# A change to a kernel

A Trainium2 kernel in raw Bass. Each change is traced through the code before it is run; then its result is given, and at the end why.

## The inputs

From the reference program:

~~~python
D_MODEL = 1024
BATCH = 1
SEQ = 512
DEPTH = 1
DEC_BATCH = 8
DEC_SEQ = 4
PAST_LEN = 2048
PAGE_SIZE = 128
POOL_WINDOWS = (2, 4, 8, 16)
N_POOL_GROUPS = len(POOL_WINDOWS)
POOL_GROUP = D_MODEL // 8
POOL_WIDTH = N_POOL_GROUPS * POOL_GROUP
POOL_BUF = max(POOL_WINDOWS) - 1
N_HEADS = 8
N_KV_HEADS = 2
HEAD_DIM = 64
GROUP = N_HEADS // N_KV_HEADS
Q_WIDTH = N_HEADS * HEAD_DIM
KV_WIDTH = N_KV_HEADS * HEAD_DIM
WINDOW = 128
ROPE_THETA = 10000.0
N_BRANCH = 2
IN_WIDTH = POOL_WIDTH + Q_WIDTH + 2 * KV_WIDTH + N_BRANCH * D_MODEL
D_FF = ((8 * D_MODEL // 3 + 127) // 128) * 128
ALPHA = (2.0 * DEPTH) ** 0.25
BETA = (8.0 * DEPTH) ** -0.25
LN_EPS = 1e-5
NEG_INF = -1e30
kernel_name = "hybrid_pool_swa_macaron_deepnorm_step"
_drawn_inputs = setup_inputs
def setup_inputs(seed: int = 0) -> dict:
    key = jax.random.key(seed)
    ks = jax.random.split(key, 32)
    f32 = jnp.float32
    wb = min(WINDOW, PAST_LEN)
    def nrm(k, shape, scale):
        return jax.random.normal(k, shape, f32) * scale
    L = DEPTH
    return {
        "x_prompt": nrm(ks[0], (BATCH, SEQ, D_MODEL), 1.0),
        "x_sample": nrm(ks[1], (DEC_BATCH, DEC_SEQ, D_MODEL), 1.0),
        "cache_pool_u": nrm(ks[2], (L, DEC_BATCH, POOL_BUF, POOL_WIDTH), 1.0),
        "cache_k_win": nrm(ks[3], (L, DEC_BATCH, wb, N_KV_HEADS, HEAD_DIM), 1.0),
        "cache_v_win": nrm(ks[4], (L, DEC_BATCH, wb, N_KV_HEADS, HEAD_DIM), 1.0),
        "w_in": nrm(ks[5], (L, D_MODEL, IN_WIDTH), D_MODEL ** -0.5),
        "pool_w_grp": nrm(ks[6], (L, N_POOL_GROUPS, POOL_GROUP, POOL_GROUP), POOL_GROUP ** -0.5),
        "pool_scale": 1.0 + nrm(ks[7], (L, POOL_WIDTH), 0.1),
        "attn_sinks": nrm(ks[8], (L, N_HEADS), 0.5),
        "w_pool_out": nrm(ks[9], (L, POOL_WIDTH, D_MODEL), POOL_WIDTH ** -0.5),
        "w_attn_out": nrm(ks[10], (L, Q_WIDTH, D_MODEL), Q_WIDTH ** -0.5),
        "w_out": nrm(ks[11], (L, D_MODEL, D_MODEL), BETA * D_MODEL ** -0.5),
        "ffn1_w1": nrm(ks[12], (L, D_MODEL, D_FF), D_MODEL ** -0.5),
        "ffn1_w3": nrm(ks[13], (L, D_MODEL, D_FF), D_MODEL ** -0.5),
        "ffn1_w2": nrm(ks[14], (L, D_FF, D_MODEL), BETA * D_FF ** -0.5),
        "ffn2_w1": nrm(ks[15], (L, D_MODEL, D_FF), D_MODEL ** -0.5),
        "ffn2_w3": nrm(ks[16], (L, D_MODEL, D_FF), D_MODEL ** -0.5),
        "ffn2_w2": nrm(ks[17], (L, D_FF, D_MODEL), BETA * D_FF ** -0.5),
        "ln1_g": 1.0 + nrm(ks[18], (L, D_MODEL), 0.02),
        "ln1_b": nrm(ks[19], (L, D_MODEL), 0.02),
        "ln2_g": 1.0 + nrm(ks[20], (L, D_MODEL), 0.02),
        "ln2_b": nrm(ks[21], (L, D_MODEL), 0.02),
        "ln3_g": 1.0 + nrm(ks[22], (L, D_MODEL), 0.02),
        "ln3_b": nrm(ks[23], (L, D_MODEL), 0.02),
    }
def setup_inputs(seed=0):
    import zlib
    import numpy as np
    out = dict(_drawn_inputs(seed))
    spreads = {}
    factors = {'attn_sinks': 48.981,
     'ln1_g': 2.865,
     'ln1_b': 2.783,
     'ln2_g': 7.78,
     'ln2_b': 16.409,
     'ln3_g': 22.589,
     'ln3_b': 23.235}
    for name, (base, spread) in spreads.items():
        noise = np.random.default_rng([zlib.crc32(name.encode()), seed]).standard_normal(out[name].shape)
        drawn = base * np.exp(spread * noise) if base else spread * noise
        out[name] = __import__('jax').numpy.asarray(drawn.astype(out[name].dtype))
    for name, factor in factors.items():
        out[name] = (out[name] * factor).astype(out[name].dtype)
    return out
~~~

## The kernel

This version passes the check below. Parts that the changes do not touch are left out, as marked.

~~~python
from contextlib import ExitStack
import numpy as np
import concourse.bass as bass
from concourse import mybir
P = 128
D = 1024
KD = D // P
SEQ = 512
DB, DS = 8, 4
NS = DB * DS
T = SEQ + NS
C = T // 2
PAST = 2048
FF = 2816
KF = FF // P // 2
POOLW = 512
WINDOWS = (2, 4, 8, 16)
NG = len(WINDOWS)
BUF = 15
SEG = BUF + DS
LINE = BUF + SEQ + DB * SEG
H, KV, HD = 8, 2, 64
GQ = H // KV
WIN = 128
NBLK = SEQ // WIN
CTXK = DB * WIN
SKEYS = CTXK + NS
QOFF, KOFF = POOLW, POOLW + H * HD
VOFF, GOFF = KOFF + KV * HD, KOFF + 2 * KV * HD
ALPHA = 2.0 ** 0.25
EPS = 1e-5
THETA = 10000.0
NEG = -1e30
SLOTS = 4
RAWS = 4
LAG = 2
UP, DOWN = 2 * KF, KD
MIX1 = 42
FFN_UNITS = 2 * (UP + DOWN)
MIX_BASE = FFN_UNITS
WO_BASE = MIX_BASE + MIX1
FFN2_BASE = WO_BASE + KD
UNITS = FFN2_BASE + FFN_UNITS
F32 = mybir.dt.float32
F32R = mybir.dt.float32r
ALU = mybir.AluOpType
ACT = mybir.ActivationFunctionType
AX = mybir.AxisListType
U_V, U_K, U_Q, U_GA, U_PA, U_GB = 4, 5, 6, 10, 18, 26
TOK_TILES = [(0, 128, 0), (128, 128, 0), (256, 16, 0), (272, 128, 1), (400, 112, 1), (512, 32, 1)]
STAGES = {1: ["poolctx"], 1.5: ["kctx"], 6: ["uout"], 8: ["vkout"], 9: ["grp0"], 10: ["grp1"], 10.5: ["S0"],
          11.5: ["S1"], 13: ["T0"], 14: ["S2"], 14.5: ["PV0"], 15: ["T1"], 16: ["S3"], 16.5: ["PV1"], 17: ["T2"],
          18: ["PV2"], 19: ["Sa"], 20: ["Sb"], 21: ["T3"], 22.5: ["PV3"], 24: ["Ta"], 25: ["Tb"], 27: ["PVs"]}
POOLED_AT = {7: (3, 2), 8: (1, 0)}
EXP_AT = [11, 12, 14.5, 17, 21]
DIVIDE_AT = [12, 13, 15, 18, 23]
GROUPS = {"grp0": (3, 2), "grp1": (1, 0)}
ROUNDS = [name for step in sorted(STAGES) for name in STAGES[step]]
READS = {"poolctx": NG, "kctx": 2, "uout": 2, "grp0": 4, "grp1": 4, "vkout": 4, "Sa": 3, "Sb": 3, "Ta": 3, "Tb": 3,
         "T0": 2, "PVs": 1}
READS |= {f"S{n}": 4 for n in range(NBLK)} | {f"T{n}": 4 for n in range(1, NBLK)} | {f"PV{n}": 1 for n in range(NBLK)}
def freed(name):
    return sum(READS[r] for r in ROUNDS[:ROUNDS.index(name) + 1])
def freed_before(name):
    return freed(name) - READS[name]
def written(name):
    return ROUNDS.index(name) + 1
def is_proj(m):
    return U_PA <= m < U_GB or m >= U_GB and (m - U_GB) % 2 == 1
def program(nc, a, out):
    ctx = ExitStack()
    with ctx:
        def sb(name, shape, dt=F32, where=None):
            return (where or ctx).enter_context(nc.sbuf_tensor(name, shape, dt))
        def sem(name):
            return ctx.enter_context(nc.semaphore(name))
# ... lines 77 to 92 left out
        soft = sb("soft", [P, 2, 6, H])
        fsum = sb("fsum", [P, 2, C])
        stat = sb("stat", [P, 2, C])
        table = sb("table", [P, 3])
# ... lines 97 to 102 left out
        MAX, NEG_MAX, SINK, SUM, DEN, REC = range(6)
# ... lines 104 to 143 left out
        psum = ctx.enter_context(nc.psum_tensor("psum", [P, 8, 512], F32))
# ... lines 145 to 147 left out
        raw_in = [sem(f"raw_in{i}") for i in range(RAWS)]
        vec_in = sem("vec_in")
        vecs_done = sem("vecs_done")
        mixer_in = sem("mixer_in")
        hi_done = sem("hi_done")
        lo_done = sem("lo_done")
        mm_done = [sem(f"mm_done{c}") for c in range(2)]
        evac = [sem(f"evac{c}") for c in range(2)]
        hid_hi_done = [sem(f"hid_hi_done{c}") for c in range(2)]
        hid_done = [sem(f"hid_done{c}") for c in range(2)]
        y_done = [sem(f"y_done{c}") for c in range(2)]
        fsum_done = [sem(f"fsum_done{c}") for c in range(2)]
        shift_mm = [sem(f"shift_mm{c}") for c in range(2)]
        shift_done = [sem(f"shift_done{c}") for c in range(2)]
        dev_done = [sem(f"dev_done{c}") for c in range(2)]
        sq_done = [sem(f"sq_done{c}") for c in range(2)]
        sqsum_done = [sem(f"sqsum_done{c}") for c in range(2)]
        stats_done = [sem(f"stats_done{c}") for c in range(2)]
        var_done = [sem(f"var_done{c}") for c in range(2)]
        std_done = [sem(f"std_done{c}") for c in range(2)]
        center_done = [sem(f"center_done{c}") for c in range(2)]
        rec_done = [sem(f"rec_done{c}") for c in range(2)]
        norm_done = [sem(f"norm_done{c}") for c in range(2)]
        aff_step = sem("aff_step")
        aff_done = [sem(f"aff_done{c}") for c in range(2)]
        act_ready = [sem(f"act_ready{c}") for c in range(2)]
        turn_done = sem("turn_done")
        turn_read = sem("turn_read")
        in_hi_done = sem("in_hi_done")
        v_step = sem("v_step")
        win_step = sem("win_step")
        win_done = sem("win_done")
        q_new_done = sem("q_new_done")
        z_done = sem("z_done")
        poolz_done = sem("poolz_done")
        m_done = [sem(f"m_done{c}") for c in range(2)]
        att_mm = sem("att_mm")
        att_free = sem("att_free")
        neg_done = sem("neg_done")
        exp_done = sem("exp_done")
        prob_done = sem("prob_done")
        yout_done = sem("yout_done")
        yout_v_done = sem("yout_v_done")
        side_stored = sem("side_stored")
        stored = sem("stored")
        block = ctx.enter_context(nc.Block())
        def tok(c):
            return slice(c * C, c * C + C)
        def unit_kind(u):
            for base in (0, FFN2_BASE):
                if base <= u < base + FFN_UNITS:
                    return KD if (u - base) % (UP + DOWN) < UP else KF
            m = u - MIX_BASE
            return NG if m < MIX1 and is_proj(m) else KD
        def bank_of(u, c):
            if MIX_BASE <= u < FFN2_BASE:
                return 2 * c + u % 2
            return 4 * c + u % ring_of(u)
        def ring_of(u):
            return 2 if MIX_BASE - DOWN <= u < FFN2_BASE or u >= UNITS - DOWN else 4
        def stat_bank(l, c):
            return 7 if c else (2, 4, 2)[l]
        def sq_slot(c, o):
            return 4 * c + (o if o < 4 else 1 + (o - 4) % 3)
        def splits(b, s, upto=DOWN + LAG - 2):
            if b + DOWN not in (MIX_BASE, FFN2_BASE, UNITS):
                return [b + s + 2]
            if b + DOWN == UNITS:
                return [b + s + 2] if s + 2 < DOWN else []
            if s < DOWN:
                return [b + s + 2]
            return [] if s == DOWN else [b + DOWN + 2, b + DOWN + 3][:upto - DOWN - LAG + 3]
        SQ_OPS = KD - 2
        def sq_op(l, o):
            return SQ_OPS * l + max(o - 1, 1)
        def y_before(l):
            return (DOWN, 2 * DOWN, 4 * DOWN)[l]
        @block.sync
        def _(sp):
            def w_tiles(w, k0, kn):
                return w[0, k0 * P:(k0 + kn) * P, :].rearrange("(k p) n -> p k n", p=P)
            def load(slot, src, kn, cols):
                first = kn // 2 if kn <= KD else KD
                sp.dma_start(raw[:, slot, 0:first, :], src[:, 0:first, cols]).then_inc(raw_in[slot], 16)
                dst = raw[:, slot, first:kn, :] if kn <= KD else ext_raw[:, slot, :, :]
                sp.dma_start(dst, src[:, first:kn, cols]).then_inc(raw_in[slot], 16)
            def raw_free(u):
                if not isinstance(u, int) or u >= RAWS:
                    sp.wait_ge(lo_done, u - (RAWS - 1))
# ... lines 237 to 302 left out
        def _(pool):
            pool.wait_ge(x_in[-1], 16)
            for i, name in enumerate(("ln1_g", "ln1_b", "ln2_g", "ln2_b", "ln3_g", "ln3_b")):
                pool.dma_start(p0[i * KD:(i + 1) * KD, 0:P], a[name][0].rearrange("(k p) -> k p", p=P)) \
                    .then_inc(vec_in, 16)
            pool.dma_start(p0[6 * KD:VEC_ROWS, 0:P], a["pool_scale"][0].rearrange("(g p) -> g p", p=P)) \
                .then_inc(vec_in, 16)
            loads = [(mean_w[:, :], a["c_mean"]), (band[:, :], a["c_band"]), (smask[:, :], a["c_smask"]),
                     (sinks[:, :], a["attn_sinks"][0:1, :].broadcast_to([P, H]))]
            for j in range(GQ):
                src = a["attn_sinks"][0:1, :].rearrange("a (k j) -> a j k", j=GQ)[:, j, :]
                loads.append((sinks_s[j * NS:(j + 1) * NS, :], src.broadcast_to([NS, KV])))
            assert len(loads) == CONST_DMAS
            for dst, src in loads:
                pool.dma_start(dst, src, allow_slow_non_contiguous=True).then_inc(consts_in, 16)
            def norm_sums(l, c, o):
                if 1 <= o < KD - 1:
                    pool.wait_ge(y_done[c], y_before(l) + o + 1)
                    if o > 1:
                        pool.wait_ge(fsum_done[c], (KD - 2) * l + o - 1)
                    elif l:
                        pool.wait_ge(stats_done[c], l)
                    if o == 2:
                        pool.wait_ge(shift_mm[c], l + 1)
                    first = y[:, 0, tok(c)] if o == 1 else fsum[:, c, :]
                    pool.tensor_tensor(fsum[:, c, :], first, y[:, o, tok(c)], ALU.add).then_inc(fsum_done[c], 1)
                for k in range(1 if o == 3 else o, o + 1) if 3 <= o < KD - 1 else ():
                    pool.wait_ge(sq_done[c], sq_op(l, k))
                    if k > 1:
                        pool.wait_ge(sqsum_done[c], (KD - 2) * l + k - 1)
                    total = sq[:, 4 * c, :]
                    pool.tensor_tensor(total, total, sq[:, sq_slot(c, k), :], ALU.add).then_inc(sqsum_done[c], 1)
            def all_norm_sums(l):
                for s in range(DOWN + LAG):
                    norm_sums(l, 0, s)
                    norm_sums(l, 1, s - LAG)
            pool.wait_ge(mm_done[0], UP)
            for name, src, n in (("k_win_sample", "cache_k_win", WIN), ("v_win_sample", "cache_v_win", WIN),
                                 ("pool_u_sample", "cache_pool_u", BUF)):
                pool.dma_start(out[name][0, :, 0:n - DS], a[src][0, :, DS:n]).then_inc(side_stored, 16)
            all_norm_sums(0)
            pool.wait_ge(mm_done[0], FFN_UNITS)
            pool.wait_ge(mm_done[1], FFN_UNITS)
            pool.memset(line[:, :, 0:BUF], 0.0).then_inc(win_step, 1)
            pool.dma_start(uctx[0:DB * BUF, :], a["cache_pool_u"][0].rearrange("b t w -> (b t) w")) \
                .then_inc(mixer_in, 16)
            for i in range(2):
                pool.dma_start(kctx[i], a["cache_k_win"][0, 4 * i:4 * i + 4].rearrange("b t h d -> t b (h d)")) \
                    .then_inc(mixer_in, 16)
            pool.dma_start(vctx[:, :, :], a["cache_v_win"][0].rearrange("b t h d -> t b (h d)")).then_inc(mixer_in, 16)
            pool.dma_start(inv_cnt[:, :, :], a["c_inv_cnt"]).then_inc(mixer_in, 16)
            pool.dma_start(cos_sin[:, :, :], a["c_cos_sin"]).then_inc(mixer_in, 16)
            pool.dma_start(grp_w[:, :, :], a["pool_w_grp"][0].rearrange("g c d -> c g d")).then_inc(mixer_in, 16)
            pool.wait_ge(att_free, freed("poolctx"))
            steps = 1
            for n, g in enumerate(reversed(range(NG))):
                for c in range(2):
                    pool.wait_ge(evac[c], MIX_BASE + n + 1)
                pool.wait_ge(win_step, steps)
                if n:
                    pool.wait_ge(win_done, n)
                src = line[:, g, :]
                for i in range(g + 1):
                    sh = 1 << i
                    lo = 2 * sh - 1
                    if i:
                        pool.wait_ge(win_step, steps)
                    dst = wins[:, 2 + n if i == g else i % 2, :]
                    ins = pool.tensor_tensor(dst[:, lo:LINE], src[:, lo:LINE], src[:, lo - sh:LINE - sh], ALU.add)
                    ins.then_inc(win_done if i == g else win_step, 1)
                    steps += i < g
                    src = dst
            pool.wait_ge(att_free, freed("uout"))
            pool.dma_start(out["pool_u_prompt"][0, 0], rows_u[0:BUF, 0, :]).then_inc(side_stored, 16)
            for b in range(DB):
                pool.dma_start(out["pool_u_sample"][0, b, BUF - DS:BUF], rows_u[b * DS:(b + 1) * DS, 1, :]) \
                    .then_inc(side_stored, 16)
            pool.wait_ge(att_free, freed("vkout"))
            for name, row in (("k_win_prompt", rows_k[:, 0, :]), ("v_win_prompt", vN[:, NBLK - 1, :])):
                pool.dma_start(out[name][0, 0].rearrange("t h d -> t (h d)"), row).then_inc(side_stored, 16)
            for name, row in (("k_win_sample", rows_k[0:NS, 1, :]), ("v_win_sample", vN[0:NS, NBLK, :])):
                for b in range(DB):
                    pool.dma_start(out[name][0, b, WIN - DS:WIN].rearrange("t h d -> t (h d)"),
                                   row[b * DS:(b + 1) * DS]).then_inc(side_stored, 16)
            all_norm_sums(1)
            all_norm_sums(2)
        @block.scalar
        def _(act):
            def split(u, kn, at=None):
                s, r = (u if at is None else at) % SLOTS, (u if at is None else at) % RAWS
                act.wait_ge(raw_in[r], u * (32 // RAWS) + (32 - r * (32 // RAWS)))
                if at is not None or u >= SLOTS:
                    act.wait_ge(mm_done[1], u - (SLOTS - 1))
                n = min(kn, KD)
                ins = act.activation(ring_hi[:, s, 0:n, :], raw[:, r, 0:n, :], ACT.Copy)
                if kn > KD:
                    ins = act.activation(ext_hi[:, s, :, :], ext_raw[:, r, :, :], ACT.Copy)
                ins.then_inc(hi_done, 1)
            def norm_beside(l, c, o):
                if o == 2:
                    act.wait_ge(shift_mm[c], l + 1)
                    act.activation(stat[:, c, :], psum[:, stat_bank(l, c), 0:C], ACT.Copy, scale=D / (2.0 * P)) \
                        .then_inc(shift_done[c], 1)
                    if c == 0:
                        act.activation(table[:, l:l + 1], mean_w[:, P:P + 1], ACT.Sqrt)
                if o >= 3:
                    for k in (2, 3) if o == 3 else (o,):
                        act.wait_ge(dev_done[c], sq_op(l, k))
                        x = sq[:, 4 * c:4 * c + 3, :] if k == 2 else sq[:, sq_slot(c, k), :]
                        act.activation(x, x, ACT.Square).then_inc(sq_done[c], 1)
            def norm_std(l, c):
                act.wait_ge(var_done[c], l + 1)
                act.activation(stat[:, c, :], stat[:, c, :], ACT.Sqrt, bias=mean_w[:, P:P + 1]) \
                    .then_inc(std_done[c], 1)
            def norm_affine(l, c):
                for i in range(KD // 2):
                    act.wait_ge(norm_done[c], (KD // 2) * l + i + 1)
                    for o in range(2 * i, 2 * i + 2):
                        ins = act.activation(y[:, o, tok(c)], y[:, o, tok(c)], ACT.Identity,
                                             bias=ln_gb[:, 2 * l + 1, o:o + 1], scale=ln_gb[:, 2 * l, o:o + 1])
                        if l < 2:
                            ins.then_inc(aff_step, 1)
                    if l < 2:
                        act.wait_ge(aff_step, KD * (2 * l + c) + 2 * i + 2)
                        ins = act.activation(act_hi[:, 2 * i:2 * i + 2, tok(c)], y[:, 2 * i:2 * i + 2, tok(c)],
                                             ACT.Copy)
                    ins.then_inc(aff_done[c], 1)
            def through(u, c, func, at=None, scale=1.0):
                act.wait_ge(mm_done[c], u + 1)
                act.wait_ge(evac[c], u)
                act.activation(tmp_a[:, c, :], psum[:, bank_of(u if at is None else at, c), 0:C], func, scale=scale) \
                    .then_inc(evac[c], 1)
            def residual(u, c, n, scale):
                if n:
                    act.wait_ge(y_done[c], n)
                through(u, c, ACT.Copy, scale=scale)
            def ffn(l, base, y_n):
                for half in range(2):
                    b = base + half * (UP + DOWN)
                    def up_step(s, u, kn):
                        if s % 2 == 0 and s < UP:
                            through(u, 0, ACT.Silu, at=b + s)
                        if s % 2 == 0 and s >= LAG:
                            through(u - LAG, 1, ACT.Silu, at=b + s - LAG)
                        if kn:
                            split(u + 2, kn, at=b + s + 2)
                    if y_n:
                        act.wait_ge(y_done[0], y_n)
                        act.wait_ge(y_done[1], y_n)
                    if l == 2 and half == 0:
                        norm_std(1, 1)
                    up_step(0, b, 0)
                    if l == 2 and half == 0:
                        norm_affine(1, 1)
                    with act.Fori(0, 4) as i:
# ... lines 458 to 461 left out
                    b += UP
                    if l == 0 and half == 0:
                        act.wait_ge(turn_done, len(TOK_TILES) + 1)
                        act.activation(vecs[:, :], psum[:, VEC_BANK, 0:VEC_ROWS], ACT.Copy).then_inc(vecs_done, 1)
                    for s in range(DOWN + LAG):
                        if s < DOWN:
                            residual(b + s, 0, y_n + s, 0.5)
                            if half == 1:
                                norm_beside(l, 0, s)
                        if half == 1 and s == DOWN:
                            norm_std(l, 0)
                        if s >= LAG:
                            residual(b + s - LAG, 1, y_n + s - LAG, 0.5)
                            if half == 1:
                                norm_beside(l, 1, s - LAG)
                            if half == 1 and s == DOWN + 1:
                                norm_affine(l, 0)
                            for u in splits(b, s, upto=DOWN + LAG - 1):
                                split(u, unit_kind(u))
                    y_n += DOWN
            for i, (t0, n, _) in enumerate(TOK_TILES):
                act.wait_ge(turn_done, i + 1)
                for h in range(2):
                    ins = act.activation(y[:, 4 * h:4 * h + 4, t0:t0 + n],
                                         psum[:, in_bank(i) + h, 0:4 * n].rearrange("p (o t) -> p o t", o=4), ACT.Copy)
                ins.then_inc(turn_read, 1)
                if i in (2, 5):
                    act.wait_ge(turn_read, i + 1)
                    for k in range(KD // 2):
                        pair = slice(2 * k, 2 * k + 2)
                        act.activation(act_hi[:, pair, tok(i // 3)], y[:, pair, tok(i // 3)], ACT.Copy) \
                            .then_inc(in_hi_done, 1)
                        if k == 0:
# ... lines 495 to 499 left out
            def epilogue(m, c):
                u = MIX_BASE + m
                bank = bank_of(u, c)
                if m < U_V:
                    act.wait_ge(mm_done[c], u + 1)
                    act.wait_ge(evac[c], u)
                    n = C if c == 0 else SEQ - C
                    ins = act.activation(line[:, NG - 1 - m, BUF + c * C:BUF + c * C + n], psum[:, bank, 0:n], ACT.Copy)
                    if c == 1:
                        seg = line[:, NG - 1 - m, BUF + SEQ:LINE].rearrange("p (b s) -> p b s", s=SEG)[:, :, BUF:SEG]
                        act.activation(seg, psum[:, bank, n:C].rearrange("p (b s) -> p b s", s=DS), ACT.Copy)
                        ins = act.activation(u_new[:, NG - 1 - m, :], psum[:, bank, n:C], ACT.Copy)
                    ins.then_inc(evac[c], 1)
                elif m == U_V:
                    act.wait_ge(mm_done[c], u + 1)
                    act.wait_ge(evac[c], u)
                    act.activation(vT[:, tok(c)], psum[:, bank, 0:C], ACT.Copy).then_inc(evac[c], 1)
                elif U_GA <= m < U_PA:
                    act.wait_ge(mm_done[c], u + 1)
                    act.wait_ge(evac[c], u)
                    act.activation(m1[:, m - U_GA, tok(c)], psum[:, bank, 0:C], ACT.Sigmoid).then_inc(evac[c], 1)
                elif m >= U_GB and not is_proj(m):
                    through(u, c, ACT.Sigmoid)
            def copy_out(dst, src):
                act.activation(dst, src, ACT.Copy).then_inc(att_free, 1)
            def att_copies(name):
                act.wait_ge(att_mm, written(name))
# ... lines 527 to 542 left out
                elif name in GROUPS:
                    for i, g in enumerate(GROUPS[name]):
                        prod = psum[:, 4 + 2 * i:6 + 2 * i, 0:C]
                        slot = (NG - 1 - g) % 3
                        if g == 0:
                            act.wait_ge(poolz_done, 1)
                        act.activation(scaled[:, slot, :].rearrange("p (c t) -> p c t", c=2), prod, ACT.Copy,
                                       scale=pscale[:, g:g + 1]).then_inc(att_free, 1)
                        act.activation(pz_hi[:, g, :].rearrange("p (c t) -> p c t", c=2), prod, ACT.Copy,
                                       scale=pscale[:, g:g + 1]).then_inc(att_free, 1)
                elif name in ("Ta", "Tb"):
# ... lines 554 to 560 left out
            def exps(i):
                act.wait_ge(neg_done, i + 1)
                st = soft[:, i % 2]
                if i == NBLK:
                    parts = [(p0[:, kv * SKEYS:(kv + 1) * SKEYS], kv) for kv in range(KV)]
                else:
                    pb = (p0, p1)[i % 2][:, 0:H * 2 * WIN].rearrange("p (h k) -> p h k", h=H)
                    parts = [(pb[:, h, (WIN if i == 0 else 0):2 * WIN], h) for h in range(H)]
                for part, h in parts:
                    act.activation(part, part, ACT.Exp, bias=st[:, NEG_MAX, h:h + 1], accum_out=st[:, SUM, h:h + 1])
                act.activation(st[:, SINK, 0:len(parts)], st[:, SINK, 0:len(parts)], ACT.Exp).then_inc(exp_done, 1)
            def beside(at):
                for name in STAGES.get(at, []):
                    if name in ("poolctx", "kctx", "uout", "vkout", *GROUPS) or name[0] == "T":
                        att_copies(name)
                if at in EXP_AT:
                    exps(EXP_AT.index(at))
# ... lines 578 to 604 left out
            for i, (t0, n, c) in enumerate(TOK_TILES):
# ... lines 606 to 608 left out
                for h in range(1 if c else 2):
                    act.activation(xin[0:n, i, 512 * h:512 * h + 512], psum[0:n, out_bank(i) + h, :], ACT.Copy) \
                        .then_inc(yout_done, 1)
        @block.vector
        def _(dve):
            steps = [0]
            def step(ins):
                ins.then_inc(v_step, 1)
                steps[0] += 1
                dve.wait_ge(v_step, steps[0])
            def split(u, kn, at=None):
                s, r = (u if at is None else at) % SLOTS, (u if at is None else at) % RAWS
                dve.wait_ge(hi_done, u + 1)
                n = min(kn, KD)
                ins = dve.tensor_tensor(ring_lo[:, s, 0:n, :], raw[:, r, 0:n, :], ring_hi[:, s, 0:n, :], ALU.subtract)
                if kn > KD:
                    ins = dve.tensor_tensor(ext_lo[:, s, :, :], ext_raw[:, r, :, :], ext_hi[:, s, :, :], ALU.subtract)
                ins.then_inc(lo_done, 1)
            def hidden(u, c, n, f, at):
# ... lines 628 to 633 left out
                dve.wait_ge(evac[c], u + 1)
                hi = hid_hi[:, f, tok(c)] if isinstance(f, int) else hid_hi[:, bass.ds(f, 1), tok(c)]
                lo = hid_lo[:, f, tok(c)] if isinstance(f, int) else hid_lo[:, bass.ds(f, 1), tok(c)]
                v = tmp_v[:, c, :] if isinstance(f, int) else tmp_v[:, c:c + 1, :]
                dve.tensor_copy(hi, v).then_inc(hid_hi_done[c], 1)
                dve.wait_ge(hid_hi_done[c], n + 1)
                dve.tensor_tensor(lo, v, hi, ALU.subtract).then_inc(hid_done[c], 1)
            def residual(u, c, o, factor):
                dve.wait_ge(evac[c], u + 1)
                dve.scalar_tensor_tensor(out=y[:, o, tok(c)], in0=y[:, o, tok(c)], scalar=factor,
                                         in1=tmp_a[:, c, :], op0=ALU.mult, op1=ALU.add).then_inc(y_done[c], 1)
            def deviation(l, c, o):
                if o < 3:
                    return
                for k in (2, 3) if o == 3 else (o,):
                    dve.wait_ge(y_done[c], y_before(l) + k + 1)
                    if k == 2:
                        dve.wait_ge(shift_done[c], l + 1)
                        if l:
                            dve.wait_ge(stats_done[c], l)
                        dve.tensor_tensor(sq[:, 4 * c:4 * c + 3, :], y[:, 0:3, tok(c)],
                                          stat[:, c:c + 1, :].broadcast_to([P, 3, C]), ALU.subtract) \
                            .then_inc(dev_done[c], 1)
                    else:
                        if k > 3:
                            dve.wait_ge(sqsum_done[c], (KD - 2) * l + k - 3)
                        dve.tensor_tensor(sq[:, sq_slot(c, k), :], y[:, k, tok(c)], stat[:, c, :], ALU.subtract) \
                            .then_inc(dev_done[c], 1)
            def norm_center(l, c):
                dve.wait_ge(stats_done[c], l + 1)
                bank = stat_bank(l, c)
                s = stat[:, c, :]
                step(dve.tensor_tensor(s, psum[:, bank, 0:C], s, ALU.subtract))
                step(dve.tensor_tensor(s, s, s, ALU.mult))
                dve.tensor_tensor(s, psum[:, bank ^ 1, 0:C], s, ALU.subtract).then_inc(var_done[c], 1)
                mean = psum[:, bank:bank + 1, 0:C].broadcast_to([P, 4, C])
                for i in range(2):
                    half = y[:, 4 * i:4 * i + 4, tok(c)]
                    ins = dve.tensor_tensor(half, half, mean, ALU.subtract)
                ins.then_inc(center_done[c], 1)
            def norm_reciprocal(l, c):
                dve.wait_ge(std_done[c], l + 1)
                dve.reciprocal(stat[:, c, :], stat[:, c, :]).then_inc(rec_done[c], 1)
            def norm_scale(l, c):
                dve.wait_ge(center_done[c], l + 1)
                dve.wait_ge(rec_done[c], l + 1)
                r = stat[:, c:c + 1, :].broadcast_to([P, 2, C])
                for i in range(KD // 2 + 1):
                    if i < KD // 2:
                        pair = y[:, 2 * i:2 * i + 2, tok(c)]
                        dve.tensor_tensor(pair, pair, r, ALU.mult).then_inc(norm_done[c], 1)
                    if i and l < 2:
                        dve.wait_ge(aff_done[c], (KD // 2) * l + i)
                        pair = slice(2 * i - 2, 2 * i)
                        dve.tensor_tensor(act_lo[:, pair, tok(c)], y[:, pair, tok(c)], act_hi[:, pair, tok(c)],
                                          ALU.subtract).then_inc(act_ready[c], 1)
            def split_act(c):
                for i in range(KD // 2):
                    dve.wait_ge(in_hi_done, KD // 2 * c + i + 1)
                    hi, v = act_hi[:, 2 * i:2 * i + 2, tok(c)], y[:, 2 * i:2 * i + 2, tok(c)]
                    dve.tensor_tensor(act_lo[:, 2 * i:2 * i + 2, tok(c)], v, hi, ALU.subtract).then_inc(act_ready[c], 1)
                    if i == 0:
                        split(3 * c, KD)
            def ffn(l, base, hid_n):
                for half in range(2):
                    b = base + half * (UP + DOWN)
                    def up_step(s, u, n, kn, f=None):
                        f = s // 2 if f is None else f
                        if s % 2 == 1 and s < UP:
                            hidden(u, 0, n, f, b + s)
                        if s % 2 == 1 and s >= LAG:
                            hidden(u - LAG, 1, n - 1, f - 1, b + s - LAG)
                        if kn:
                            split(u + 2, kn, at=b + s + 2)
                    if l == 2 and half == 0:
                        norm_center(1, 1)
                        split(b + 3, KD)
                        norm_reciprocal(1, 1)
# ... lines 712 to 721 left out
                    for s in range(DOWN + LAG):
                        if s < DOWN:
                            residual(b + s, 0, s, 1.0 if half else ALPHA)
                            if half == 1:
                                deviation(l, 0, s)
                        if half == 1 and s == DOWN:
                            norm_center(l, 0)
                        if s >= LAG:
                            residual(b + s - LAG, 1, s - LAG, 1.0 if half else ALPHA)
                            if half == 1:
                                deviation(l, 1, s - LAG)
                            if half == 1 and s == DOWN:
                                norm_reciprocal(l, 0)
                            if half == 1 and s == DOWN + 1:
                                norm_scale(l, 0)
                            for u in splits(b, s):
# ... lines 738 to 743 left out
            def rotate(u, c, dst):
# ... lines 745 to 747 left out
                x = psum[:, bank_of(u, c), 0:C]
                step(dve.tensor_tensor(tmp_v[:, c, :], x, cos_sin[:, 0, tok(c)], ALU.mult))
                half = HD // 2
                for q in range(0, P, half):
                    to = q + half if q % HD == 0 else q - half
                    ins = dve.tensor_tensor(tmp_r[to:to + half], x[q:q + half, :],
                                            cos_sin[q:q + half, 1, tok(c)], ALU.mult)
                step(ins)
                dve.tensor_tensor(dst, tmp_v[:, c, :], tmp_r, ALU.add).then_inc(evac[c], 1)
            def epilogue(m, c):
                u = MIX_BASE + m
                if m == U_K:
                    rotate(u, c, kT[:, tok(c)])
                elif U_Q <= m < U_GA:
                    rotate(u, c, qT[:, m - U_Q, tok(c)])
                    if m == U_GA - 1 and c == 1:
                        dve.wait_ge(evac[1], u + 1)
                        dve.tensor_copy(q_new[:, :].rearrange("p (j t) -> p j t", j=GQ), qT[:, :, SEQ:T]) \
                            .then_inc(q_new_done, 1)
                elif is_proj(m):
# ... lines 768 to 770 left out
                    if m < U_GB:
                        gate = m1[:, m - U_PA, tok(c)]
                        dve.tensor_tensor(gate, prod, gate, ALU.mult) \
                            .then_inc(evac[c], 1)
# ... lines 775 to 779 left out
                    dve.wait_ge(evac[c], u + 1)
                    step(dve.tensor_tensor(tmp_v[:, c, :], tmp_v[:, c, :], m1[:, o, tok(c)], ALU.add))
                    step(dve.tensor_copy(m_hi[:, o, tok(c)], tmp_v[:, c, :]))
                    dve.tensor_tensor(m_lo[:, o, tok(c)], tmp_v[:, c, :], m_hi[:, o, tok(c)], ALU.subtract) \
                        .then_inc(m_done[c], 1)
            def pooled(g):
# ... lines 786 to 793 left out
                head, tail = slice(BUF, BUF + max(WINDOWS)), slice(BUF + max(WINDOWS), LINE)
                step(dve.tensor_tensor(scratch, total[:, head], inv_cnt[:, g, :], ALU.mult))
                dve.tensor_tensor(line[:, g, head], scratch, line[:, g, head], ALU.subtract)
                dve.scalar_tensor_tensor(out=line[:, g, tail], in0=total[:, tail], scalar=1.0 / WINDOWS[g],
                                         in1=line[:, g, tail], op0=ALU.mult, op1=ALU.subtract).then_inc(z_done, 1)
            def grouped(name):
                dve.wait_ge(z_done, NG)
                for i, g in enumerate(GROUPS[name]):
                    dve.wait_ge(att_free, freed_before(name) + 2 * i + 2)
                    dve.tensor_tensor(pz_lo[:, g, :], scaled[:, (NG - 1 - g) % 3, :], pz_hi[:, g, :], ALU.subtract) \
                        .then_inc(poolz_done, 1)
            def scores(name):
                dve.wait_ge(att_mm, written(name))
                if name in ("Sa", "Sb"):
                    i, kv = NBLK, "ab".index(name[1])
                    if kv == 0:
                        dve.wait_ge(att_mm, written("T2"))
                    for n, (bank, k0, kn) in enumerate(((4, 0, 512), (5, 512, 512), (6, CTXK, NS))):
                        dve.scalar_tensor_tensor(out=p0[:, kv * SKEYS + k0:kv * SKEYS + k0 + kn],
                                                 in0=psum[:, bank, 0:kn], scalar=HD ** -0.5,
                                                 in1=smask[:, k0:k0 + kn], op0=ALU.mult, op1=ALU.add) \
                            .then_inc(att_free, 1)
# ... lines 816 to 818 left out
                else:
# ... lines 820 to 824 left out
                    hn, sink = H, sinks
                    mask = band[:, k0:2 * WIN].rearrange("p (a k) -> p a k", a=1).broadcast_to([P, 2, 2 * WIN - k0])
                    for b in range(4):
                        src = psum[:, 4 + b, :].rearrange("p (h k) -> p h k", h=2)[:, :, k0:2 * WIN]
# ... lines 829 to 831 left out
                st = soft[:, i % 2]
                step(dve.tensor_reduce(st[:, MAX, 0:hn], pb, AX.X, ALU.max))
                step(dve.tensor_tensor(st[:, MAX, 0:hn], st[:, MAX, 0:hn], sink[:, 0:hn], ALU.max))
                dve.tensor_scalar(st[:, NEG_MAX, 0:hn], st[:, MAX, 0:hn], -1.0, None, ALU.mult)
                dve.tensor_tensor(st[:, SINK, 0:hn], sink[:, 0:hn], st[:, MAX, 0:hn], ALU.subtract) \
                    .then_inc(neg_done, 1)
            def divide(i):
# ... lines 839 to 842 left out
                else:
                    k0 = WIN if i == 0 else 0
                    pb = (p0, p1)[i % 2][:, 0:H * 2 * WIN].rearrange("p (h k) -> p h k", h=H)[:, :, k0:2 * WIN]
                    hn = H
                step(dve.tensor_tensor(st[:, DEN, 0:hn], st[:, SUM, 0:hn], st[:, SINK, 0:hn], ALU.add))
                step(dve.reciprocal(st[:, REC, 0:hn], st[:, DEN, 0:hn]))
                for h in range(hn):
                    ins = dve.tensor_scalar(pb[:, h, :], pb[:, h, :], st[:, REC, h:h + 1], None, ALU.mult)
                ins.then_inc(prob_done, 1)
            def attended(name):
                dve.wait_ge(att_mm, written(name))
                if name == "PVs":
                    t0, n = SEQ, NS
                else:
                    t0, n = int(name[2]) * WIN, WIN
                o = psum[:, 4, 0:GQ * n].rearrange("p (j t) -> p j t", j=GQ)
                step(dve.tensor_copy(att_hi[:, :, t0:t0 + n], o))
                dve.tensor_tensor(att_lo[:, :, t0:t0 + n], o, att_hi[:, :, t0:t0 + n], ALU.subtract) \
                    .then_inc(att_free, 1)
            def beside(at):
                for name in STAGES.get(at, []):
                    if name in GROUPS:
                        grouped(name)
                    elif name[0] == "S":
                        scores(name)
                    elif name[0:2] == "PV":
                        attended(name)
                for g in POOLED_AT.get(at, ()):
                    pooled(g)
                if at in DIVIDE_AT:
                    divide(DIVIDE_AT.index(at))
# ... lines 874 to 910 left out
        def _(pe):
            def weights(s, k, hi):
                if k < KD:
                    return (ring_hi if hi else ring_lo)[:, s, k, :]
                return (ext_hi if hi else ext_lo)[:, s, k - KD, :]
# ... lines 916 to 930 left out
            def act_wait(l, c):
                return lambda k: pe.wait_ge(act_ready[c], (KD // 2) * l + k // 2 + 1) if k % 2 == 0 else None
            def shift(l, c):
                pe.wait_ge(fsum_done[c], (KD - 2) * l + 1)
                pe.wait_ge(consts_in, 16 * CONST_DMAS)
                pe.matmul(psum[:, stat_bank(l, c), 0:C], mean_w[:, 0:P], fsum[:, c, :], start=True, stop=True) \
                    .then_inc(shift_mm[c], 1)
            def stats(l, c):
                bank = stat_bank(l, c)
                pe.wait_ge(shift_done[c], l + 1)
                pe.wait_ge(fsum_done[c], (KD - 2) * (l + 1))
                pe.matmul(psum[:, bank, 0:C], mean_w[:, 0:P], fsum[:, c, :], start=True, stop=False)
                pe.wait_ge(sqsum_done[c], (KD - 2) * (l + 1))
                pe.matmul(psum[:, bank ^ 1, 0:C], mean_w[:, 0:P], sq[:, 4 * c, :], start=True, stop=False)
                pe.wait_ge(y_done[c], y_before(l) + KD)
                pe.matmul(psum[:, bank, 0:C], mean_w[:, 0:P], y[:, KD - 1, tok(c)], start=False, stop=True)
                pe.wait_ge(sq_done[c], sq_op(l, KD - 1))
                pe.matmul(psum[:, bank ^ 1, 0:C], mean_w[:, 0:P], sq[:, sq_slot(c, KD - 1), :], start=False,
                          stop=True).then_inc(stats_done[c], 1)
            def ffn(l, base, act_l, hid_n):
                for half in range(2):
                    b = base + half * (UP + DOWN)
                    fresh = half == 0
                    def up(s, u, c):
                        ready = act_wait(act_l, c) if isinstance(u, int) and u == base else None
                        part(u, c, KD, act_hi, act_lo, at=s, ready=ready)
                    def up_static(s, c):
                        part(b + s, c, KD, act_hi, act_lo, ready=act_wait(act_l, c) if fresh and s == 0 else None)
                    if l == 2 and half == 0:
                        pe.wait_ge(evac[1], b - 1)
# ... lines 961 to 982 left out
                    def hid_wait(c):
                        return lambda k: pe.wait_ge(hid_done[c], hid_n + k + 1)
# ... lines 985 to 999 left out
            def turn_in(i):
                t0, n, _ = TOK_TILES[i]
                pe.wait_ge(x_in[i], 16)
                if i >= 3:
                    pe.wait_ge(turn_read, i - 2)
                for o in range(KD):
                    ins = pe.transpose(psum[:, in_bank(i) + o // 4, (o % 4) * n:(o % 4 + 1) * n],
                                       xin[0:n, i, o * P:(o + 1) * P], ident[0:n, 0:n])
                ins.then_inc(turn_done, 1)
            def turn_out(i, t0, n, c):
                if c == 0:
                    pe.wait_ge(evac[i // 2], UNITS)
                if i >= 3:
                    pe.wait_ge(yout_done, 2 * (i - 3) + 2)
                for o in range(KD):
                    if o % 2 == 0:
                        pe.wait_ge(aff_done[c], KD + o // 2 + 1)
                    ins = pe.transpose(psum[0:n, out_bank(i) + o // 4, (o % 4) * P:(o % 4 + 1) * P],
                                       y[:, o, t0:t0 + n], ident[:, :])
                ins.then_inc(turn_done, 1)
# ... lines 1020 to 1116 left out
            def mix_part(m, c):
                u = MIX_BASE + m
                if not is_proj(m):
                    part(u, c, KD, act_hi, act_lo, ready=act_wait(1, c) if m == 0 else None)
                elif m < U_GB:
                    if m == U_PA:
                        pe.wait_ge(poolz_done, NG)
                    part(u, c, NG, pz_hi, pz_lo)
                else:
                    if m == U_GB + 1:
                        pe.wait_ge(att_free, freed("PVs" if c else "PV2"))
                    part(u, c, NG, att_hi, att_lo)
            def beside(at):
                for name in STAGES.get(at, []):
                    attend(name)
# ... lines 1132 to 1139 left out
                def m_wait(c):
                    return lambda k: pe.wait_ge(m_done[c], k + 1)
# ... lines 1142 to 1155 left out
VEC_BANK = (UP + 1) % 4
def in_bank(i):
    return 2 + 2 * (i % 3)
def out_bank(i):
    return 2 * (i % 3)
CONST_DMAS = 4 + GQ
MIXER_DMAS = 7
VEC_DMAS = 7
VEC_ROWS = 6 * KD + NG
SIDE_STORES = 3 + 1 + DB + 2 + 2 * DB
def constants():
    f = np.float32
    tok_pos = np.concatenate([np.arange(SEQ), PAST + np.tile(np.arange(DS), DB)]).astype(f)
# ... lines 1169 to 1183 left out
INS = ["x_prompt", "x_sample", "cache_pool_u", "cache_k_win", "cache_v_win", "w_in", "pool_w_grp", "pool_scale",
       "attn_sinks", "w_pool_out", "w_attn_out", "w_out", "ffn1_w1", "ffn1_w3", "ffn1_w2", "ffn2_w1", "ffn2_w3",
       "ffn2_w2", "ln1_g", "ln1_b", "ln2_g", "ln2_b", "ln3_g", "ln3_b"]
OUTS = {"y_prompt": (1, SEQ, D), "y_sample": (DB, DS, D), "pool_u_prompt": (1, 1, BUF, POOLW),
# ... lines 1188 to 1190 left out
def kernel(**inputs):
    import concourse.bacc as bacc
    from concourse.bass_utils import run_bass_kernel_spmd
    nc = bacc.Bacc("TRN2", target_bir_lowering=False, num_devices=1)
    arrays = {name: np.ascontiguousarray(inputs[name]) for name in INS}
    arrays.update(constants())
    a = {name: nc.dram_tensor(f"in_{name}", v.shape, F32, kind="ExternalInput").ap() for name, v in arrays.items()}
    out = {name: nc.dram_tensor(f"out_{name}", shape, F32, kind="ExternalOutput").ap() for name, shape in OUTS.items()}
    program(nc, a, out)
    r = run_bass_kernel_spmd(nc, [{f"in_{name}": v for name, v in arrays.items()}], core_ids=[0])
    return tuple(r.results[0][f"out_{name}"] for name in OUTS)
~~~

## The check

Each version is built for the chip and then run in the instruction-level simulator with its race detector on. The run must end, and the outputs must be finite and agree with the reference within bounds. A version can fail by a data race, a semaphore race, a deadlock, NaN or inf, wrong values, a read of memory that it has not written, or a refusal by the build. The simulator fills memory that was never written with NaN and refuses most reads of bytes that still belong to an earlier tile.

## Change 1, to the kernel above

~~~diff
--- before.py
+++ after.py
@@ -166,6 +166,8 @@
         var_done = [sem(f"var_done{c}") for c in range(2)]
         std_done = [sem(f"std_done{c}") for c in range(2)]
         center_done = [sem(f"center_done{c}") for c in range(2)]
+        center_done_2 = [sem(f"center_done_2{c}") for c in range(2)]
+        mean_done = [sem(f"mean_done{c}") for c in range(2)]
         rec_done = [sem(f"rec_done{c}") for c in range(2)]
         norm_done = [sem(f"norm_done{c}") for c in range(2)]
         aff_step = sem("aff_step")
@@ -207,6 +209,8 @@
             return 2 if MIX_BASE - DOWN <= u < FFN2_BASE or u >= UNITS - DOWN else 4
         def stat_bank(l, c):
             return 7 if c else (2, 4, 2)[l]
+        def pool_centers(l, c):
+            return (l, c) != (0, 1)
         def sq_slot(c, o):
             return 4 * c + (o if o < 4 else 1 + (o - 4) % 3)
         def splits(b, s, upto=DOWN + LAG - 2):
@@ -321,7 +325,9 @@
                     if o > 1:
                         pool.wait_ge(fsum_done[c], (KD - 2) * l + o - 1)
                     elif l:
-                        pool.wait_ge(stats_done[c], l)
+                        pool.wait_ge(center_done[c], l)
+                        if pool_centers(l - 1, c):
+                            pool.wait_ge(center_done_2[c], (KD // 4) * (l - c))
                     if o == 2:
                         pool.wait_ge(shift_mm[c], l + 1)
                     first = y[:, 0, tok(c)] if o == 1 else fsum[:, c, :]
@@ -332,15 +338,25 @@
                         pool.wait_ge(sqsum_done[c], (KD - 2) * l + k - 1)
                     total = sq[:, 4 * c, :]
                     pool.tensor_tensor(total, total, sq[:, sq_slot(c, k), :], ALU.add).then_inc(sqsum_done[c], 1)
-            def all_norm_sums(l):
+            def norm_center(l, c):
+                pool.wait_ge(mean_done[c], l + 1)
+                for i in range(KD // 4, KD // 2):
+                    pair = y[:, 2 * i:2 * i + 2, tok(c)]
+                    pool.tensor_tensor(pair, pair, fsum[:, c:c + 1, :].broadcast_to([P, 2, C]), ALU.subtract) \
+                        .then_inc(center_done_2[c], 1)
+            def norm(l):
                 for s in range(DOWN + LAG):
                     norm_sums(l, 0, s)
+                    if s == DOWN:
+                        norm_center(l, 0)
                     norm_sums(l, 1, s - LAG)
+                if pool_centers(l, 1):
+                    norm_center(l, 1)
             pool.wait_ge(mm_done[0], UP)
             for name, src, n in (("k_win_sample", "cache_k_win", WIN), ("v_win_sample", "cache_v_win", WIN),
                                  ("pool_u_sample", "cache_pool_u", BUF)):
                 pool.dma_start(out[name][0, :, 0:n - DS], a[src][0, :, DS:n]).then_inc(side_stored, 16)
-            all_norm_sums(0)
+            norm(0)
             pool.wait_ge(mm_done[0], FFN_UNITS)
             pool.wait_ge(mm_done[1], FFN_UNITS)
             pool.memset(line[:, :, 0:BUF], 0.0).then_inc(win_step, 1)
@@ -384,8 +400,8 @@
                 for b in range(DB):
                     pool.dma_start(out[name][0, b, WIN - DS:WIN].rearrange("t h d -> t (h d)"),
                                    row[b * DS:(b + 1) * DS]).then_inc(side_stored, 16)
-            all_norm_sums(1)
-            all_norm_sums(2)
+            norm(1)
+            norm(2)
         @block.scalar
         def _(act):
             def split(u, kn, at=None):
@@ -411,6 +427,8 @@
                         x = sq[:, 4 * c:4 * c + 3, :] if k == 2 else sq[:, sq_slot(c, k), :]
                         act.activation(x, x, ACT.Square).then_inc(sq_done[c], 1)
             def norm_std(l, c):
+                act.wait_ge(stats_done[c], l + 1)
+                act.activation(fsum[:, c, :], psum[:, stat_bank(l, c), 0:C], ACT.Copy).then_inc(mean_done[c], 1)
                 act.wait_ge(var_done[c], l + 1)
                 act.activation(stat[:, c, :], stat[:, c, :], ACT.Sqrt, bias=mean_w[:, P:P + 1]) \
                     .then_inc(std_done[c], 1)
@@ -663,14 +681,13 @@
                 dve.wait_ge(stats_done[c], l + 1)
                 bank = stat_bank(l, c)
                 s = stat[:, c, :]
-                step(dve.tensor_tensor(s, psum[:, bank, 0:C], s, ALU.subtract))
+                dve.wait_ge(mean_done[c], l + 1)
+                step(dve.tensor_tensor(s, fsum[:, c, :], s, ALU.subtract))
                 step(dve.tensor_tensor(s, s, s, ALU.mult))
                 dve.tensor_tensor(s, psum[:, bank ^ 1, 0:C], s, ALU.subtract).then_inc(var_done[c], 1)
-                mean = psum[:, bank:bank + 1, 0:C].broadcast_to([P, 4, C])
-                for i in range(2):
-                    half = y[:, 4 * i:4 * i + 4, tok(c)]
-                    ins = dve.tensor_tensor(half, half, mean, ALU.subtract)
-                ins.then_inc(center_done[c], 1)
+                tiles = y[:, 0:KD // 2 if pool_centers(l, c) else KD, tok(c)]
+                mean = fsum[:, c:c + 1, :].broadcast_to([P, tiles.shape[1], C])
+                dve.tensor_tensor(tiles, tiles, mean, ALU.subtract).then_inc(center_done[c], 1)
             def norm_reciprocal(l, c):
                 dve.wait_ge(std_done[c], l + 1)
                 dve.reciprocal(stat[:, c, :], stat[:, c, :]).then_inc(rec_done[c], 1)
@@ -680,6 +697,8 @@
                 r = stat[:, c:c + 1, :].broadcast_to([P, 2, C])
                 for i in range(KD // 2 + 1):
                     if i < KD // 2:
+                        if i >= KD // 4 and pool_centers(l, c):
+                            dve.wait_ge(center_done_2[c], (KD // 4) * (l - c) + i - KD // 4 + 1)
                         pair = y[:, 2 * i:2 * i + 2, tok(c)]
                         dve.tensor_tensor(pair, pair, r, ALU.mult).then_inc(norm_done[c], 1)
                     if i and l < 2:
~~~

### Trace

1. The hunks, in order.
- New semaphores `center_done_2[c]` and `mean_done[c]`.
- `pool_centers(l, c)` is false only for (0,1).
- Pool `norm_sums` at o==1, l>0: the `stats_done` wait is replaced by `center_done[c] >= l` and `center_done_2[c] >= 2*(l-c)`. It guards `fsum[:, c]`.
- New Pool `norm_center`: waits on `mean_done`, subtracts `fsum[:, c]` from `y` tiles 4:6 and 6:8, and increments `center_done_2`. `norm(l)` places it.
- `all_norm_sums` calls become `norm`.
- ACT `norm_std`: waits on `stats_done`, copies PSUM `stat_bank(l, c)` into `fsum[:, c]`, increments `mean_done`, then waits on `var_done`.
- DVE `norm_center`: waits on `mean_done`, reads the mean from `fsum`, and centres tiles 0:4, or 0:8 for (0,1).
- DVE `norm_scale`: waits on `center_done_2` for i = 2, 3.

2. Legality. Pool's operands are `y` and `fsum`, both SBUF and both starting at partition 0, so no PSUM operand reaches GpSimd. ACT reads PSUM and writes fp32 SBUF. DVE's two SBUF inputs start in quadrant 0. Six banks' use is unchanged, no tensor is added, and four semaphores are added.

3. Counts of `center_done_2`, two per call. For c=0 the totals are 2, 4, 6 after l = 0, 1, 2. For c=1 they are 0, 2, 4.
- `norm_scale` waits for `2*(l-c)+i-1`. (0,0): 1, 2. (1,0): 3, 4. (2,0): 5, 6. (1,1): 1, 2. (2,1): 3, 4. Each value names the pair about to be scaled.
- `norm_sums` waits for `2*(l-c)`. (1,0): 2. (2,0): 4. (2,1): 2. For (1,1) the wait is skipped, and `center_done[1] >= 1` covers all eight tiles there.
- `mean_done[c]` rises once per `norm_std(l, c)`, and both waiters ask for l+1. All counts agree.

4. Can ACT's write of `fsum[:, c]` meet an earlier access? PE reads it in `shift` and in the first matmul of `stats`. The last matmul of `stats` carries `stats_done`, and the Trainium skill (PSUM — Partial Sum Buffer) states that matmuls start and complete in program order. Pool's six sums precede the matmul through `pe.wait_ge(fsum_done[c], (KD - 2) * (l + 1))`. The line `act.wait_ge(stats_done[c], l + 1)` closes both.

5. Who reads the mean before Pool overwrites `fsum` at o==1 of the next norm? DVE's first `step` is waited on at once, and the centring increments `center_done`, which Pool awaits. Pool's own pairs are covered by the `center_done_2` wait. The removed `stats_done >= l` wait is implied by the chain `center_done` ← `mean_done` ← `stats_done`. That wait also guarded nothing in `sq` that DVE's `deviation` does not guard with its own `stats_done` wait.

6. Pool's write of `y` tiles 4..7. Earlier accesses are DVE's residual writes, DVE's deviation reads, Pool's sums and PE's read of `y[:, 7]`.
- Residuals: PE waited for `y_done >= y_before(l)+8`.
- Deviations 4..6: `dev_done` → `sq_done` → `sqsum_done` → PE. Deviation 7 goes through `pe.wait_ge(sq_done[c], sq_op(l, KD - 1))`.
- Pool's sums: `fsum_done`.
All of these end in `stats_done` → `mean_done`, which Pool awaits. DVE's tiles 0:4 are disjoint from Pool's. Later readers pass through the step 3 waits and `norm_done`.

7. PSUM. The mean bank is 2, 4, 2 for c=0 and 7 for c=1. DVE no longer reads it, and DVE reads `bank ^ 1` only after `mean_done`, so ACT and DVE do not share a bank. Must the next PE writer wait for ACT's read? DVE's centring follows `mean_done`, so any later DVE signal still implies that read has finished. The read now ends earlier than the old DVE read did. The PE waits themselves lie in `ffn`, `part`, `attend` and `turn_out`, which are partly left out.

8. New dependency: DVE's `norm_center` now stalls until ACT reaches `norm_std`. Can ACT, before that line, need DVE work that comes after `norm_center`? Take c=0 in `ffn`, half 1, s=8.
- ACT has finished s=7: `residual(b+7, 0)`, `norm_beside(l, 0, 7)`, `residual(b+5, 1, y_n+5)`, `norm_beside(l, 1, 5)`, and `split(b+9)` unless l=2.
- `y_done[1] >= y_n+5` comes from DVE's s=6. `dev_done` for (0,7) and (1,5) come from DVE's s=7.
- `split(b+9)` waits `mm_done[1] >= b+6`, which `residual(b+5, 1)` already required. It also waits for the load, which needs `lo_done >= b+6`. DVE's `split(b+5)` ran at s=3.
- `stats_done[0]` was already awaited by DVE at this point and gated ACT through `var_done`, so ACT's earlier wait adds no new edge.
No cycle forms for c=0 in the FFN.

9. (1,1), at l=2, half 0. DVE's order is `norm_center(1, 1)`, `split(b + 3)`, `norm_reciprocal`. ACT's order is `y_done[0] >= y_n`, `y_done[1] >= y_n`, `norm_std(1, 1)`.
- The `y_done` increments come from norm 1's residuals, which precede the deviations and therefore `norm_center(1, 1)`.
- Do ACT's earlier splits need DVE's `split(b+3)`, which is now behind `mean_done`? ACT's `split(b+3)` needs `lo_done >= b` through `raw_free`, which is unit b-1. It also needs `mm_done[1] >= b`, from units up to b-1. Neither depends on DVE's `split(b+3)`.
- PE's `stats(1, 1)` was already ahead of DVE's `split(b+3)` through the `stats_done` wait.
This place is closed on the printed lines.

10. Pool's order. `norm_center(l, 0)` at s=8 now blocks `norm_sums(l, 1, 6)` until `mean_done[0]`. Does `stats(l, 0)` need that sum?
- It needs only c=0 counters, and Pool finishes its own, `fsum_done[0]` and `sqsum_done[0]`, at s=6.
- Pool's s=6 also runs `norm_sums(l, 1, 4)` and s=7 runs (1,5), before the new wait.
- DVE's `deviation(l, 1, 7)` waits `sqsum_done[1] >= 6l+4`, given at Pool's s=6.
- `stats(l, 1)` needs `norm_sums(l, 1, 6)`. It writes bank 7 after c=1's last down unit, so it is the later of the two. PE's order is left out.

11. Pool's trailing `norm_center(l, 1)`. For l=0 it is skipped, so the mixer loads are not held behind `norm_std(0, 1)`. For l=1 it waits for the start of ACT's `ffn(2)`, and `norm(2)` is needed only in half 1. For l=2 it is Pool's last work. DVE's `norm_scale(l, 0)` at s=9 waits for Pool, which needs only `mean_done[0]`.

12. Values. The mean is an fp32 Copy of the same bank. Each tile is centred once: 0:4 by DVE and 4:8 by Pool, or 0:8 by DVE for (0,1). Variance is still E[(y−shift)²] − (mean−shift)². Pool's two pair writes touch different tiles and read only ACT's data.

13. Left out: the positions of `norm_std` and `norm_center` for (0,1), (1,0) and (2,1), and PE's waits before reusing the stat banks. No finding rests on them.

14. Weighing. No printed line gives a race, a count mismatch or a cycle. The riskiest new access is the reuse of `fsum[:, c]` as the mean, with two readers. It is closed by `pool.wait_ge(center_done[c], l)` and the `center_done_2` wait beneath it. The remaining risk is a wait cycle through `mean_done` in the unprinted mixer code for (0,1) or (1,0). The forecast is a pass.

Verdict before the run: it passes the check (chance of passing: 72 in 100).

### Result

The version passed the check.

## Why change 1 passed

A near version failed with a data race:

~~~text
PsumBankConflict: PSUM bank conflict (core 0): DVE READ(psum) and the earlier Activation READ(psum) both use PSUM bank 2, partitions 0-31, and nothing orders them: the earlier instruction is Activation instruction #187 and engine DVE is only synchronized with Activation instructions through #186.
Prior Instruction I-1497 : ACT Activation wait:S[stats_done0]>=1 out=[dt.float32@fsum_set:[[544, 128], [1, 272]]] in=[dt.float32@psum_set+1024:[[4096, 128], [1, 272]], 0, 1, 0] func=ActivationFunctionType.Copy  update:S[mean_done0]++1
[cut]
~~~

From that version to this one (the hunks that bear on the fault; 4 others are left out):

~~~diff
--- before.py
+++ after.py
@@ -677,10 +682,11 @@
                 bank = stat_bank(l, c)
                 s = stat[:, c, :]
-                step(dve.tensor_tensor(s, psum[:, bank, 0:C], s, ALU.subtract))
+                dve.wait_ge(mean_done[c], l + 1)
+                step(dve.tensor_tensor(s, fsum[:, c, :], s, ALU.subtract))
                 step(dve.tensor_tensor(s, s, s, ALU.mult))
                 dve.tensor_tensor(s, psum[:, bank ^ 1, 0:C], s, ALU.subtract).then_inc(var_done[c], 1)
-                half = y[:, 0:KD // 2, tok(c)]
-                dve.tensor_tensor(half, half, psum[:, bank:bank + 1, 0:C].broadcast_to([P, KD // 2, C]),
-                                  ALU.subtract).then_inc(center_done[c], 1)
+                tiles = y[:, 0:KD // 2 if pool_centers(l, c) else KD, tok(c)]
+                mean = fsum[:, c:c + 1, :].broadcast_to([P, tiles.shape[1], C])
+                dve.tensor_tensor(tiles, tiles, mean, ALU.subtract).then_inc(center_done[c], 1)
             def norm_reciprocal(l, c):
                 dve.wait_ge(std_done[c], l + 1)
~~~

The weak place is the mean's PSUM bank, `stat_bank(l, c)`. The change adds an ACT reader there: `act.activation(fsum[:, c, :], psum[:, stat_bank(l, c), 0:C], ACT.Copy)`.

The rule comes from the Trainium skill (PSUM — Partial Sum Buffer), and the message agrees with it. Two engines on one bank and quadrant at once collide, reads against reads included, and colliding readers mostly get wrong data.

In the near version DVE's `norm_center` still read `psum[:, bank, 0:C]` twice. Both engines waited only on `stats_done`. The message names I-1497, the ACT Copy with `wait:S[stats_done0]>=1` and offset `+1024`, which is 2 × 512, bank 2, `stat_bank(0, 0)`. The DVE instruction is cut; it is likely the first `step`.

The original kernel had the same DVE reads. There ACT's only printed read of that bank within the norm was the shift copy, ordered ahead of DVE by `dve.wait_ge(shift_done[c], l + 1)`.

This version takes both DVE reads from `fsum[:, c]`, so DVE touches only `bank ^ 1` (3, 5, 3, or 6). `dve.wait_ge(mean_done[c], l + 1)` orders those `fsum` reads after ACT's write. `pool.wait_ge(center_done[c], l)` keeps the next norm's sum from overwriting the mean while DVE reads it; a version lacking that ordering with these reads is not shown. The pass is the simulator's; the chip is not run.

The trace in hindsight. Step 7 decided it: DVE no longer reads the mean bank. Step 14 ranked the `fsum` reuse riskiest; the near version broke on the bank.

False steps:
- Step 2, "Six banks' use is unchanged": banks 2, 4 and 7 change reader from DVE to ACT.
- Step 11, Pool "needs only `mean_done[0]`": Pool first passes `norm_sums(l, 1, 5)`, needing `y_done[1] >= y_before(l)+6` and `sq_done[1] >= 6l+4`, both from s=7, so no cycle forms.
- Step 12, "read only ACT's data": they also read their own `y` pair.

Steps 7, 9 and 10 rested partly on left-out orders, so step 13's "No finding rests on them" is false too: step 7 leaves the reuse of the mean bank to PE waits that are not printed. The finished run settles the feared `mean_done` cycle in the mixer.

To carry over. When a change adds a ScalarE or VectorE read of a PSUM bank, list the other engine's reads of that bank and quadrant too. Two readers of one bank and quadrant on different engines, released only by the same matmul semaphore, are unordered, so let one wait for the other or read an SBUF copy behind the copy's semaphore.
